# Layer-norm statistics of the second output projection moved from bn_stats on the vector engine to accumulated row sums plus a squared pass on the scalar engine

A Trainium2 kernel in raw Bass, reviewed for correctness before it was run.

## The reference

~~~python
import math
import jax, jax.numpy as jnp
from jax import lax
import numpy as np
D_MODEL = 1024
BATCH = 1
SEQ = 2048
DEPTH = 2
CHUNK = 64
N_A_LAYERS = DEPTH // 2
N_B_LAYERS = DEPTH - N_A_LAYERS
RET_HEADS = D_MODEL // 256
RET_QK_DIM = D_MODEL // RET_HEADS
RET_V_DIM = 2 * D_MODEL // RET_HEADS
RET_WIDTH = RET_HEADS * RET_V_DIM
RET_IN = 2 * D_MODEL + 2 * RET_WIDTH
ROPE_BASE = 10000.0
SWA_HEADS = 16
SWA_KV_HEADS = 4
SWA_GROUP = SWA_HEADS // SWA_KV_HEADS
SWA_HEAD_DIM = D_MODEL // SWA_HEADS
SWA_WIDTH = SWA_HEADS * SWA_HEAD_DIM
SWA_IN = 2 * SWA_WIDTH
KV_WIDTH = 2 * SWA_KV_HEADS * SWA_HEAD_DIM
WINDOW = 128
WINDOW_CHUNKS = WINDOW // CHUNK
BAND = WINDOW_CHUNKS * CHUNK
REL_BUCKETS = 32
REL_MAX_DIST = 128
DN_ALPHA = (2 * DEPTH) ** 0.25
DN_BETA = (8 * DEPTH) ** -0.25
LN_EPS = 1e-5
GN_EPS = 1e-5
NEG_INF = -1e30
kernel_name = "yoco_retention_swa_sink_hybrid"
def rope(t, pos):
    half = t.shape[-1] // 2
    freqs = ROPE_BASE ** (-jnp.arange(half, dtype=jnp.float32) / half)
    ang = pos[:, None].astype(jnp.float32) * freqs[None, :]
    cos = jnp.cos(ang)[None, :, None, :]
    sin = jnp.sin(ang)[None, :, None, :]
    t1, t2 = t[..., :half], t[..., half:]
    return jnp.concatenate([t1 * cos - t2 * sin, t1 * sin + t2 * cos], axis=-1)
def t5_bucket(rp):
    nb = REL_BUCKETS // 2
    max_exact = nb // 2
    n = jnp.abs(rp)
    large = max_exact + (jnp.log(jnp.maximum(n, 1).astype(jnp.float32) / max_exact)
                         / math.log(REL_MAX_DIST / max_exact) * (nb - max_exact)).astype(jnp.int32)
    large = jnp.minimum(large, nb - 1)
    return jnp.where(rp > 0, nb, 0) + jnp.where(n < max_exact, n, large)
def post_norm(res, out, g, b):
    z = DN_ALPHA * res.astype(jnp.float32) + out.astype(jnp.float32)
    mu = z.mean(-1, keepdims=True)
    var = jnp.square(z - mu).mean(-1, keepdims=True)
    z = (z - mu) * lax.rsqrt(var + LN_EPS) * g.astype(jnp.float32) + b.astype(jnp.float32)
    return z.astype(res.dtype)
def retention_layer(x, w_in, w_out, pos):
    bsz, s, _ = x.shape
    nc = s // CHUNK
    h = x @ w_in
    q, k, v, g = jnp.split(h, [D_MODEL, 2 * D_MODEL, 2 * D_MODEL + RET_WIDTH], axis=-1)
    q = rope(q.reshape(bsz, s, RET_HEADS, RET_QK_DIM).astype(jnp.float32), pos)
    k = rope(k.reshape(bsz, s, RET_HEADS, RET_QK_DIM).astype(jnp.float32), pos) * RET_QK_DIM ** -0.5
    v = v.reshape(bsz, s, RET_HEADS, RET_V_DIM).astype(jnp.float32)
    def chunks(t):
        return t.reshape(bsz, nc, CHUNK, RET_HEADS, -1).transpose(0, 3, 1, 2, 4)
    qc, kc, vc = chunks(q), chunks(k), chunks(v)
    log_g = jnp.log(1.0 - jnp.exp2(-5.0 - jnp.arange(RET_HEADS, dtype=jnp.float32)))
    idx = jnp.arange(CHUNK)
    diff = idx[:, None] - idx[None, :]
    dec = jnp.where(diff >= 0, jnp.exp(log_g[:, None, None] * jnp.maximum(diff, 0).astype(jnp.float32)), 0.0)
    att = jnp.einsum('bhncd,bhnmd->bhncm', qc, kc) * dec[None, :, None]
    inner = jnp.einsum('bhncm,bhnme->bhnce', att, vc)
    xi = jnp.exp(log_g[:, None] * (idx + 1).astype(jnp.float32))[None, :, :, None]
    zeta = jnp.exp(log_g[:, None] * (CHUNK - 1 - idx).astype(jnp.float32))[None, :, :, None]
    g_chunk = jnp.exp(log_g * CHUNK)[None, :, None, None]
    def step(state, inp):
        qn, kn, vn = inp
        cross = jnp.einsum('bhcd,bhde->bhce', qn, state) * xi
        state = state * g_chunk + jnp.einsum('bhcd,bhce->bhde', kn * zeta, vn)
        return state, cross
    init = jnp.zeros((bsz, RET_HEADS, RET_QK_DIM, RET_V_DIM), jnp.float32)
    _, cross = lax.scan(step, init, (qc.transpose(2, 0, 1, 3, 4), kc.transpose(2, 0, 1, 3, 4), vc.transpose(2, 0, 1, 3, 4)))
    r = inner + cross.transpose(1, 2, 0, 3, 4)
    mu = r.mean(-1, keepdims=True)
    var = jnp.square(r - mu).mean(-1, keepdims=True)
    r = (r - mu) * lax.rsqrt(var + GN_EPS)
    r = r.transpose(0, 2, 3, 1, 4).reshape(bsz, s, RET_WIDTH).astype(x.dtype)
    return (jax.nn.silu(g) * r) @ w_out
def band_chunks(t, nc):
    bsz = t.shape[0]
    tc = t.reshape(bsz, nc, CHUNK, SWA_KV_HEADS, SWA_HEAD_DIM)
    tp = jnp.pad(tc, ((0, 0), (WINDOW_CHUNKS - 1, 0), (0, 0), (0, 0), (0, 0)))
    return jnp.concatenate([tp[:, w:w + nc] for w in range(WINDOW_CHUNKS)], axis=2)
def swa_layer(x, w_in, w_out, sinks, k_band, v_band, bias, key_valid):
    bsz, s, _ = x.shape
    nc = s // CHUNK
    h = x @ w_in
    q, gate = jnp.split(h, 2, axis=-1)
    q = q.reshape(bsz, nc, CHUNK, SWA_KV_HEADS, SWA_GROUP, SWA_HEAD_DIM) * SWA_HEAD_DIM ** -0.5
    sc = jnp.einsum('bncvgd,bnkvd->bvgnck', q, k_band, preferred_element_type=jnp.float32)
    sc = sc + bias[None, :, :, None]
    sc = jnp.where(key_valid[:, None, :], sc, NEG_INF)
    sink = sinks.astype(jnp.float32).reshape(1, SWA_KV_HEADS, SWA_GROUP, 1, 1, 1)
    m = jnp.maximum(sc.max(-1, keepdims=True), sink)
    p = jnp.exp(sc - m)
    p = p / (p.sum(-1, keepdims=True) + jnp.exp(sink - m))
    o = jnp.einsum('bvgnck,bnkvd->bncvgd', p.astype(v_band.dtype), v_band)
    o = o.reshape(bsz, s, SWA_WIDTH)
    return (o * jax.nn.silu(gate)) @ w_out
def setup_inputs(seed: int = 0) -> dict:
    key = jax.random.key(seed)
    ks = jax.random.split(key, 10)
    x = jax.random.normal(ks[0], (BATCH, SEQ, D_MODEL), jnp.float32)
    ret_w_in = jax.random.normal(ks[1], (N_A_LAYERS, D_MODEL, RET_IN), jnp.float32) * D_MODEL ** -0.5
    ret_w_out = jax.random.normal(ks[2], (N_A_LAYERS, RET_WIDTH, D_MODEL), jnp.float32) * (RET_WIDTH ** -0.5 * DN_BETA)
    swa_w_in = jax.random.normal(ks[3], (N_B_LAYERS, D_MODEL, SWA_IN), jnp.float32) * D_MODEL ** -0.5
    swa_w_out = jax.random.normal(ks[4], (N_B_LAYERS, SWA_WIDTH, D_MODEL), jnp.float32) * (SWA_WIDTH ** -0.5 * DN_BETA)
    swa_w_kv = jax.random.normal(ks[5], (D_MODEL, KV_WIDTH), jnp.float32) * D_MODEL ** -0.5
    swa_sinks = jax.random.normal(ks[6], (N_B_LAYERS, SWA_HEADS), jnp.float32) * 0.5
    rel_bias_table = jax.random.normal(ks[7], (REL_BUCKETS, SWA_HEADS), jnp.float32) * 0.5
    ln_gain = 1.0 + 0.02 * jax.random.normal(ks[8], (DEPTH, D_MODEL), jnp.float32)
    ln_bias = 0.02 * jax.random.normal(ks[9], (DEPTH, D_MODEL), jnp.float32)
    return {"x": x, "ret_w_in": ret_w_in, "ret_w_out": ret_w_out, "swa_w_in": swa_w_in,
            "swa_w_out": swa_w_out, "swa_w_kv": swa_w_kv, "swa_sinks": swa_sinks,
            "rel_bias_table": rel_bias_table, "ln_gain": ln_gain, "ln_bias": ln_bias}
def reference(x, ret_w_in, ret_w_out, swa_w_in, swa_w_out, swa_w_kv, swa_sinks, rel_bias_table, ln_gain, ln_bias):
    bsz, s, _ = x.shape
    nc = s // CHUNK
    pos = jnp.arange(s)
    qi = jnp.arange(CHUNK)[:, None]
    kk = jnp.arange(BAND)[None, :]
    rel = kk - (WINDOW_CHUNKS - 1) * CHUNK - qi
    bias = rel_bias_table[t5_bucket(rel)].astype(jnp.float32)
    bias = bias.transpose(2, 0, 1).reshape(SWA_KV_HEADS, SWA_GROUP, CHUNK, BAND)
    key_chunk = jnp.arange(nc)[:, None] + jnp.arange(BAND)[None, :] // CHUNK - (WINDOW_CHUNKS - 1)
    key_valid = key_chunk >= 0
    k_band = v_band = None
    for i in range(DEPTH):
        if i < N_A_LAYERS:
            out = retention_layer(x, ret_w_in[i], ret_w_out[i], pos)
        else:
            if i == N_A_LAYERS:
                kv = x @ swa_w_kv
                k_sh, v_sh = jnp.split(kv, 2, axis=-1)
                k_band = band_chunks(k_sh.reshape(bsz, s, SWA_KV_HEADS, SWA_HEAD_DIM), nc)
                v_band = band_chunks(v_sh.reshape(bsz, s, SWA_KV_HEADS, SWA_HEAD_DIM), nc)
            j = i - N_A_LAYERS
            out = swa_layer(x, swa_w_in[j], swa_w_out[j], swa_sinks[j], k_band, v_band, bias, key_valid)
        x = post_norm(x, out, ln_gain[i], ln_bias[i])
    return x
_drawn_inputs = setup_inputs
def setup_inputs(seed=0):
    import zlib
    import numpy as np
    out = dict(_drawn_inputs(seed))
    spreads = {}
    factors = {'swa_sinks': 35.358, 'rel_bias_table': 4.176}
    for name, (base, spread) in spreads.items():
        noise = np.random.default_rng([zlib.crc32(name.encode()), seed]).standard_normal(out[name].shape)
        drawn = base * np.exp(spread * noise) if base else spread * noise
        out[name] = __import__('jax').numpy.asarray(drawn.astype(out[name].dtype))
    for name, factor in factors.items():
        out[name] = (out[name] * factor).astype(out[name].dtype)
    return out
~~~

## The kernel before

This version passed the check below.

Parts that the change does not touch are left out, as marked.

~~~python
from contextlib import ExitStack
import numpy as np
import concourse.bass as bass
from concourse import mybir
ALU = mybir.AluOpType
ACT = mybir.ActivationFunctionType
AX = mybir.AxisListType
F32 = mybir.dt.float32
F32R = mybir.dt.float32r
P = 128
D = 1024
SEQ = 2048
SB = 512
HT = SB // 2
NS = SEQ // SB
NT = SB // P
KD = D // P
RH, RQ, RV = 4, 256, 512
RW = RH * RV
CHUNK = 64
NCH = SB // CHUNK
HEADS, KVH, HD = 16, 4, 64
KVC = KVH * HD
BAND = 128
NREL = 192
BUCKETS, MAX_DIST = 32, 128
ALPHA = 4.0 ** 0.25
EPS = 1e-5
NEG_INF = -1e30
DECAY = [1.0 - 2.0 ** (-5 - h) for h in range(RH)]
STATE_DECAY = [float(d ** P) for d in DECAY]
VG_ORDER = ("P1", "P2", "P6", "P5", "P7", "P4", "P3")
OUT_ORDER = ("P1", "P2", "P6", "P5", "P7", "P3", "P4")
ORDER = {"vg": VG_ORDER, "ro": OUT_ORDER, "so": OUT_ORDER}
IN_X = ("P1", "P6", "P7", "P4")
OPENS = ("P1", "P2", "P5")
RAW_B = {"P1": (0, 0), "P2": (1, 0), "P3": (1, 1)}
T_INDEX = {"P6": 0, "P5": 1, "P4": 2, "P7": 3}
VG_SLOT = {"P1": 0, "P2": 2, "P6": 3, "P5": 4, "P7": 5, "P4": 6, "P3": 7}
RO_SLOT = {"P1": 0, "P2": 1, "P6": 2, "P5": 3, "P7": 0, "P3": 1, "P4": 2}
SO_SLOT = {"P1": 2, "P2": 1, "P6": 6, "P5": 4, "P7": 3, "P3": 7, "P4": 5}
PAIRS = []
# ... lines 43 to 51 left out
NP = len(PAIRS)
HEAD = 18
VG = 4
RO, KV = 72, 100
Q0, Q1, G0, G1, SO = 104, 108, 112, 116, 120
assert NP == 134
INC = [{"vg": 2, "ro": 2, "so": 2, "kv": (2, 1, 1, 2)[i]}.get(kind, 4) for kind, _, _, i in PAIRS]
CUM = [sum(INC[:p]) for p in range(NP + 1)]
def used(g):
    return g // NP * CUM[NP] + CUM[g % NP + 1] if g >= 0 else 0
def by_bank(s, p):
    return s == NS - 1 and p >= SO + 10
def full(s, p, m):
    if by_bank(s, p):
        return s * CUM[NP] + CUM[p - PAIRS[p][3]] + 2 * (m + 1)
    return s * CUM[NP] + CUM[p] + m + 1
def bank_of(q, j):
    return j if q in IN_X else 2 + j
X_BANKS, Y_BANKS = 0, 1
FILLS = [[p for p, (_, _, q, i) in enumerate(PAIRS) if i == 0 and (q is None or (q in IN_X) == (c == X_BANKS))]
         for c in range(2)]
def prior(s, p, m):
# ... lines 74 to 76 left out
    return 2 * (s * len(FILLS[c]) + n) - int(in_turn and m % 2 == 0)
def emptied(s, p, m):
    c = m // 2
    return 2 * (s * len(FILLS[c]) + FILLS[c].index(p)) + m % 2 + 1
def first_pair(kind, h, q):
    return PAIRS.index((kind, h, q, 0))
HS, LS = 4, 5
AHEAD, LOAD_AHEAD = 3, 4
KEPT_IN = {}
KEPT = sorted(KEPT_IN)
# ... lines 87 to 92 left out
LOADED, KEEPS, SPLITS = [], [], []
# ... lines 94 to 99 left out
T_SETS = 28
RO_SET, SO_SET = 16, 24
T_PLAN = [(0, 0, -1, 1), (1, 1, -1, 1), (2, 2, -1, 2), (3, 3, -1, 2), (4, 0, 8, 11), (5, 1, 9, 13), (6, 2, 10, 14),
# ... lines 103 to 106 left out
T_BUF = [b for _, b, _, _ in T_PLAN]
T_NTH = [T_BUF[:i + 1].count(T_BUF[i]) for i in range(T_SETS)]
UNITS = [(0, c) for c in range(NCH)] + [(1, c) for c in range(NCH)]
NU = len(UNITS)
STEPS = NU + 3
# ... lines 112 to 119 left out
RO_PARTS = [("P1", 0), ("P1", 1), ("P2", 0), ("P2", 1), ("P6", 0), ("P6", 1), ("P5", 0), ("P5", 1),
            ("P7", 0), ("P7", 1), ("P3", 0), ("P3", 1), ("P4", 0), ("P4", 1)]
RO_SPLITS = {61: 0, 63: 1, 65: 2, 76: 3, 78: 4, 80: 5, 81: 6, 82: 7, 85: 8, 86: 9, 87: 10, 89: 11, 90: 12, 92: 13}
RO_SUMS = {67: "S3A", 70: "S3B", 71: "S2A", 73: "S4A", 74: "S1A", 79: "S2B", 81: "S1B", 83: "S4B"}
S3A, S3B, S2A, S4A, S1A, S2B, S1B, S4B = range(1, 9)
SO_SPLITS = {SO - 2: (0,), SO - 1: (1, 2), SO + 1: (3,), SO + 3: (4,), SO + 4: (5,), SO + 6: (6,), SO + 7: (7,)}
TURN_BANK = (4, 6, 7, 4)
X_LOADS = (SO + 3, SO + 6, SO + 9, SO + 11)
NEXT_SUMS = (Q0, Q0 + 1, Q0 + 2, Q0 + 3)
SUM_LOADS = {SO + 10: 1, SO + 12: 0, 1: 2, 3: 3}
# ... lines 130 to 132 left out
def build(nc, a):
    with ExitStack() as ctx:
        base = [(nc.sbuf_base + 31) // 32 * 32]
        def at(name, shape, off, dt=F32):
            return nc.alloc_sbuf_tensor_at(name, shape, dt, offset=off)
        def reserve(nbytes):
            off = base[0]
            base[0] += (nbytes + 31) // 32 * 32
            assert base[0] <= nc.sbuf_usable_end, base[0]
            return off
        def sb(name, shape, dt=F32):
            return at(name, shape, reserve(4 * int(np.prod(shape[1:]))), dt)
        KB = 1024
        X = reserve(64 * KB)
# ... lines 147 to 157 left out
        R = reserve(32 * KB)
# ... lines 159 to 162 left out
        QR = reserve(8 * KB)
# ... lines 164 to 167 left out
        ST = reserve(8 * KB)
# ... lines 169 to 179 left out
        W = reserve(LS * 4 * KB)
        stage = at("stage", [P, LS, 2, 512], W)
        w_lo = at("w_lo", [P, LS, 2, 512], W, F32R)
        Z = reserve(16 * KB)
        v_raw = at("v_raw", [P, NT, RV], Z)
        v_lo = at("v_lo", [P, NT, RV], Z, F32R)
        v_hi = at("v_hi", [P, NT, RV], Z + 8 * KB, F32R)
        r_out = at("r_out", [P, NT, RV], Z + 8 * KB)
        z = at("z", [P, NT, D], Z)
        xbuf_first = at("xbuf_first", [P, KD, SB], Z)
        G = reserve(8 * KB)
        sg = at("sg", [P, NT, RV], G)
        gb = at("gb", [P, 2, D], G)
        table = at("table", [BUCKETS, HEADS], G)
        onehot = at("onehot", [BUCKETS, NREL], G + 1 * KB)
        brow = sb("brow", [HEADS, NREL])
        state = sb("state", [P, 2, 2, RV])
        QT, KT = reserve(4 * KB), reserve(4 * KB)
        qrT = at("qrT", [P, 2, SB], QT)
        krT = at("krT", [P, 2, SB], KT)
        sum_hi = [at(f"sum_hi{i}", [P, 4, HT], off, F32R) for i, off in enumerate((QT, KT))]
        kk_hi = sb("kk_hi", [P, 2, RQ], F32R)
        kk_lo = sb("kk_lo", [P, 2, RQ], F32R)
        att = sb("att", [P, P])
        att_hi = sb("att_hi", [P, 2, P], F32R)
        att_lo = sb("att_lo", [P, 2, P], F32R)
        cs = sb("cs", [P, 4, SB])
        ident = sb("ident", [P, P])
        mask = sb("mask", [P, P])
        kcar = sb("kcar", [P, KVH, CHUNK])
        vcar = sb("vcar", [P, KVC])
        sink = sb("sink", [P, 8])
        half = sb("half", [P, 1])
        fence = sb("fence", [P, 1])
        stats = sb("stats", [P, 4, 2, 6])
        mv = sb("mv", [P, 4, 2])
        ve = sb("ve", [P, 4])
        rstd = sb("rstd", [P, 4])
        nmr = sb("nmr", [P, 4])
        lowest = sb("lowest", [P, 4])
        rsum = sb("rsum", [P, 4])
        rinv = sb("rinv", [P, 2, 4])
        accs = ctx.enter_context(nc.psum_tensor("accs", [P, 4, 512], F32))
        acc = [accs[:, m, :] for m in range(4)]
        bank = [None] * 4 + [ctx.enter_context(nc.psum_tensor(f"bank{i}", [P, 512], F32)) for i in range(4, 8)]
        def signal(name):
            return ctx.enter_context(nc.semaphore(name))
        w_loaded = [signal(f"w_loaded{i}") for i in range(LS)]
        w_hi_made, w_split, products = signal("w_hi_made"), signal("w_split"), signal("products")
        x_free, y_free = signal("x_free"), signal("y_free")
        acc_free = [x_free, x_free, y_free, y_free]
        rope_loaded = signal("rope_loaded")
        x_loaded = [signal(f"x_loaded{w}") for w in range(4)]
        res_loaded = [signal(f"res_loaded{t}") for t in range(NT)]
        gb_loaded, kv_moved = signal("gb_loaded"), signal("kv_moved")
        stored = [signal(f"stored{i}") for i in range(2)]
# ... lines 236 to 247 left out
        x_summed, xs_hi, xs_split = signal("x_summed"), signal("xs_hi"), signal("xs_split")
        r_summed, ro_hi, ro_split = signal("r_summed"), signal("ro_hi"), signal("ro_split")
        o_summed, so_hi, so_split = signal("o_summed"), signal("so_hi"), signal("so_split")
        turned, r_copied = signal("turned"), signal("r_copied")
        x1_turned, x1_hi_made, x1_split = signal("x1_turned"), signal("x1_hi_made"), signal("x1_split")
        q_roped, k_roped = signal("q_roped"), signal("k_roped")
        q_hi_made, q_split = signal("q_hi_made"), signal("q_split")
        v_hi_made, v01_split = signal("v_hi_made"), signal("v01_split")
        gate_made = signal("gate_made")
        state_hi_made, state_split = signal("state_hi_made"), signal("state_split")
        scored, ret_ready = signal("scored"), signal("ret_ready")
        r_full, dstate_full, state_ready = signal("r_full"), signal("dstate_full"), signal("state_ready")
        var_ready, rstd_ready, nmr_ready = signal("var_ready"), signal("rstd_ready"), signal("nmr_ready")
        r_normed, gated, z_normed = signal("r_normed"), signal("gated"), signal("z_normed")
        ln_dve, ln_pool = signal("ln_dve"), signal("ln_pool")
        carried, carry_saved = signal("carried"), signal("carry_saved")
        s_full, s_read, p_exped = signal("s_full"), signal("s_read"), signal("p_exped")
        lowest_ready = signal("lowest_ready")
        p_inv, p_normed, pT_full, pT_copied = signal("p_inv"), signal("p_normed"), signal("pT_full"), signal("pT_copied")
        o_full, o_copied = signal("o_full"), signal("o_copied")
        gT_made = signal("gT_made")
        og_pool, og_dve = signal("og_pool"), signal("og_dve")
        dve_chain, pool_chain = signal("dve_chain"), signal("pool_chain")
        const_loaded, ident_loaded, table_loaded = signal("const_loaded"), signal("ident_loaded"), signal("table_loaded")
        bias_made, bias_copied, bias_spread = signal("bias_made"), signal("bias_copied"), signal("bias_spread")
        init_done = signal("init_done")
        w_in, w_out, w_sout = a["ret_w_in"][0], a["ret_w_out"][0], a["swa_w_out"][0]
        w_qk = w_in[:, 0:2 * D].rearrange("(k p) (c h n) -> p k c h n", p=P, c=2, h=RH)
        w_vg = w_in[:, 2 * D:].rearrange("(u k p) (j h n) -> p u k j h n", p=P, u=2, j=2, h=RH)
        w_ro = w_out.rearrange("(u k p) (j n) -> p u k j n", p=P, u=2, j=2)
        w_so = w_sout.rearrange("(u k p) (j n) -> p u k j n", p=P, u=2, j=2)
# ... lines 279 to 284 left out
        REP = CHUNK * NREL
# ... lines 286 to 337 left out
        SO_PARTS = [("P1", 2, lambda: o_part(0, 0, 4), 0, 4), ("P2", 1, lambda: o_part(0, 4, 6), 0, 2),
# ... lines 339 to 341 left out
        X_SUM_SLOT = (3, 4, 5, 7)
        SUM_PART = (3, 0, 1, 2)
# ... lines 344 to 362 left out
        def _(sp):
# ... lines 364 to 400 left out
            def store(s, t):
                sp.wait_ge(ln_dve, 8 * s + NT + t + 1)
                if s == NS - 1 and t < NT - 1:
                    sp.wait_ge(ln_pool, t + 1)
# ... lines 405 to 432 left out
            for s in range(NS):
                for p in range(NP):
# ... lines 435 to 456 left out
                    H = RH * s + h
# ... lines 458 to 510 left out
        def _(pe):
# ... lines 512 to 700 left out
            def attend(s, k):
                if k < NU:
# ... lines 703 to 706 left out
                    if c == 0:
                        for m in range(4):
                            pe.wait_ge(acc_free[m], emptied(s, Q1 if g else Q0, m))
                    need(pe, s_read, NU * s + k)
                    for i in range(4):
# ... lines 712 to 739 left out
            for s in range(NS):
                for p in range(NP):
                    kind = PAIRS[p][0]
                    h, j = divmod(p, HEAD)
                    H = RH * s + h
# ... lines 745 to 782 left out
        def _(act):
            copy = nc.scalar.activation
            def make_hi(g):
# ... lines 786 to 789 left out
                wait_kept(act, g - HS)
                copy(w_hi[:, g % HS], stage[:, g % LS], ACT.Copy).then_inc(w_hi_made, 1)
            def empty(s, p, m, dst, func=ACT.Copy, scale=1.0, last=None):
                act.wait_ge(products, full(s, p if last is None else last, m))
                src = acc[m].rearrange("p (c q) -> p c q", q=CHUNK) if len(dst.shape) == 3 else acc[m]
                return copy(dst, src, func, scale=scale)
            def split_x(s, w):
                act.wait_ge(x_loaded[w], 16 * (s + 1))
                if s > 0:
                    act.wait_ge(products, used((s - 1) * NP + SO + (3 if w < 2 else 5)))
                copy(x_pair(w, 0), x_rows_of(s, w), ACT.Copy).then_inc(x_hi, 1)
            def split_x_sum(n):
                act.wait_ge(x_summed, (2, 3, 1, 4)[n])
                copy(xs[:, X_SUM_SLOT[n], 0], first_x_sum(n), ACT.Copy).then_inc(xs_hi, 1)
            def next_sum_hi(s, n):
                act.wait_ge(parts_summed, s + 1)
                if n == 0:
                    act.wait_ge(scored, 16 * (s + 1))
                if n > 1:
                    act.wait_ge(sums_stored[n % 2], 64 * s + 32)
                copy(sum_hi[n % 2][:], parts[SUM_PART[n]][:], ACT.Copy).then_inc(sums_hi, 1)
            def split_ro(s, n):
                q, b = RO_PARTS[n]
# ... lines 813 to 830 left out
                else:
                    act.wait_ge(r_copied, 16 * (s + 1))
                    act.wait_ge(products, used(s * NP + RO + 11))
                copy(ro_dest(n, 0), ro_source(n), ACT.Copy).then_inc(ro_hi, 1)
            def split_so(s, n):
                q = SO_PARTS[n][0]
# ... lines 837 to 843 left out
                elif q in ("P6", "P5", "P7", "P3"):
                    act.wait_ge(o_summed, 4 * s + {"P6": 2, "P5": 3, "P7": 1, "P3": 4}[q])
                    act.wait_ge(products, used(s * NP + SO - 1))
                    act.wait_ge(o_full, NU * (s + 1))
                else:
                    act.wait_ge(og_dve, 3 * (s + 1))
                    act.wait_ge(o_full, NU * (s + 1))
                copy(hi, src, ACT.Copy).then_inc(so_hi, 1)
            def state_to_hi(H, t):
                s, h = divmod(H, RH)
# ... lines 854 to 861 left out
                need(act, r_full, n)
                copy(st_hi[:], state[:, h % 2], ACT.Copy).then_inc(state_hi_made, 1)
            def norm_r(H, t):
                act.wait_ge(nmr_ready, 4 * H + t + 1)
                copy(r_out[:, t, :], bank[5][:], ACT.Identity, bias=nmr[:, t:t + 1],
                     scale=rstd[:, t:t + 1]).then_inc(r_normed, 1)
            def copy_r(H, t):
                s, h = divmod(H, RH)
                if t == 0:
                    if s == 0:
                        wait_stored(act, last_set(h))
                    elif h < 2:
                        act.wait_ge(so_split, 8 * s)
                    else:
                        act.wait_ge(x_split, 4 * (s + 1))
                act.wait_ge(turned, 4 * H + t + 1)
                copy(rT[:, 4 * h:4 * h + 4, t * P:(t + 1) * P],
                     bank[TURN_BANK[t]][:].rearrange("p (e n) -> p e n", e=4), ACT.Copy).then_inc(r_copied, 1)
            def norm_last_z(t):
                act.wait_ge(nmr_ready, 16 * NS + t + 1)
                copy(z[:, t, 512:D], z[:, t, 512:D], ACT.Identity, bias=nmr[:, t:t + 1],
                     scale=rstd[:, t:t + 1]).then_inc(z_normed, 1)
            def turn_x1_hi(s, t):
                for g in range(2):
                    u = 2 * t + g
                    act.wait_ge(x1_turned, 8 * s + u + 1)
                    if t == 0:
                        act.wait_ge(products, used(s * NP + RO + 23))
                    copy(x1_hi[:, 4 * g:4 * g + 4, t * P:(t + 1) * P],
                         bank[4 + u % 4][:].rearrange("p (e n) -> p e n", e=4), ACT.Copy).then_inc(x1_hi_made, 1)
            for w in range(4):
                split_x(0, w)
                if w < AHEAD:
                    make_hi(w)
            for s in range(NS):
                for p in range(NP):
                    g = s * NP + p
                    h, j = divmod(p, HEAD)
                    H = RH * s + h
                    hi_behind = h < RH - 1 and j == VG + 9 or p in (VG + 3, VG + 5, RO + 8, KV - 1, KV + 2, KV + 3, Q0 + 3)
                    if first_step(p) is None and not hi_behind:
                        make_hi(g + AHEAD)
                    if p == 0 and s > 0:
                        split_x(s, 2)
                        split_x(s, 3)
                    if h < RH and j < VG:
                        if h > 0 and j == 0:
                            state_to_hi(H - 1, 3)
                            norm_r(H - 1, 2)
                        if h > 0 and j == 2:
                            norm_r(H - 1, 3)
                        if h > 0 and j == 3:
                            copy_r(H - 1, 0)
                            copy_r(H - 1, 1)
                        if s == 0 and h == 0 and j == 3:
                            split_x_sum(0)
                            split_x_sum(1)
                        if j == 3:
                            need(act, scored, 4 * H)
                            if h == 0:
                                wait_sums_stored(act, s, (0,))
                            act.wait_ge(products, full(s, p, 1))
                            copy(qrT[:], accs[:, 0:2, :], ACT.Copy).then_inc(x_free, 2)
                    if h < RH and j >= VG:
                        v = j - VG
# ... lines 927 to 932 left out
                        if v == 1:
# ... lines 934 to 937 left out
                            need(act, dstate_full, 8 * H)
                            act.wait_ge(products, full(s, p, 1))
                            copy(v_raw[:, 0:2, :], accs[:, 0:2, :], ACT.Copy).then_inc(x_free, 2)
                        if v == 3:
                            act.wait_ge(q_roped, H + 1)
                            copy(qr_hi[:], qrT[:], ACT.Copy).then_inc(q_hi_made, 1)
                            if h == 0:
                                make_hi(g + AHEAD)
                        if v == 4:
                            act.wait_ge(y_free, emptied(s, first_pair("vg", h, "P2"), 3))
                            need(act, turned, 4 * H)
                            if h == 0:
                                need(act, stored[1], 32 * s)
                            copy(v_hi[:, 0:2, :], v_raw[:, 0:2, :], ACT.Copy).then_inc(v_hi_made, 1)
                        if v == 5:
                            need(act, gated, 4 * H)
# ... lines 954 to 958 left out
                            if h == 0:
                                make_hi(g + AHEAD)
                            act.wait_ge(products, full(s, p, 1))
                            copy(sg[:, 0:2, :], accs[:, 0:2, :], ACT.Copy).then_inc(x_free, 2)
                        if v == 8:
                            state_to_hi(H, 1)
                            norm_r(H, 0)
                        if v == 9:
                            for i in range(2):
                                empty(s, p, i, sg[:, 2 + i, :]).then_inc(acc_free[i], 1)
                            if h < RH - 1:
                                make_hi(g + AHEAD)
                        if v == 10:
                            act.wait_ge(y_free, emptied(s, first_pair("vg", h, "P5"), 3))
                            copy(sg[:, 2:4, :], sg[:, 2:4, :], ACT.Silu).then_inc(gate_made, 1)
                        if v == 11:
                            state_to_hi(H, 2)
                            norm_r(H, 1)
                            act.wait_ge(products, full(s, p, 1))
                            copy(v_hi[:, 2:4, :], accs[:, 0:2, :], ACT.Copy).then_inc(v_hi_made, 1)
                        if v == 13:
                            act.wait_ge(y_free, emptied(s, first_pair("vg", h, "P3"), 3))
                            copy(sg[:, 0:2, :], sg[:, 0:2, :], ACT.Silu).then_inc(gate_made, 1)
                    if p == RO:
                        state_to_hi(H - 1, 3)
# ... lines 984 to 1002 left out
                    if p == KV + 2:
                        act.wait_ge(products, full(s, KV + 3, 0))
                        for e in range(2):
                            rows = slice(e * HD, (e + 1) * HD)
                            cp = copy(kT[rows, e, CHUNK:], acc[0][rows, :], ACT.Copy)
                        cp.then_inc(acc_free[0], 1)
                        make_hi(g + AHEAD)
                        make_hi(g + AHEAD + 1)
                    if s + 1 < NS and p in NEXT_SUMS[:2]:
                        next_sum_hi(s, NEXT_SUMS.index(p))
                    if p in (Q0 + 3, Q1 + 3):
# ... lines 1014 to 1017 left out
                        for m in (0, 1):
                            empty(s, p - 3, m, qT[:, :, 4 * c + m, :], scale=-HD ** -0.5, last=p)\
                                .then_inc(acc_free[m], 1)
                    if p == Q0 + 3:
                        make_hi(g + AHEAD)
                    for k in range(STEPS):
# ... lines 1024 to 1026 left out
                        if 0 <= u < NU:
                            act.wait_ge(pT_full, NU * s + u + 1)
                            need(act, o_full, NU * s + u - 1)
                            copy(prT[:, u % 2, :], bank[5][:], ACT.Copy).then_inc(pT_copied, 1)
                        u = k - 3
                        if 0 <= u < NU:
# ... lines 1033 to 1047 left out
                        if p == G0 + 3 and step_place(k)[1] == 0:
# ... lines 1049 to 1051 left out
                            for m in range(4):
                                empty(s, G0, m, sgT[:, :, m, :], ACT.Silu, last=p).then_inc(acc_free[m], 1)
                    if s + 1 < NS and p in NEXT_SUMS[2:]:
                        next_sum_hi(s, NEXT_SUMS.index(p))
                    if p == G1 + 3:
                        for m in range(4):
                            empty(s, G1, m, sgT[:, :, 4 + m, :], ACT.Silu, last=p).then_inc(acc_free[m], 1)
                    for n in SO_SPLITS.get(p, ()):
                        split_so(s, n)
# ... lines 1061 to 1066 left out
        def _(dve):
            chain = [0]
            sub, add = ALU.subtract, ALU.add
            def mark(ins):
                chain[0] += 1
                ins.then_inc(dve_chain, 1)
            def link(ins):
                mark(ins)
                dve.wait_ge(dve_chain, chain[0])
# ... lines 1076 to 1116 left out
            def variance(i, parts):
                nc.vector.tensor_copy(fence[:], half[:])
                link(nc.vector.bn_aggr(mv[:, i, :], parts))
                nc.vector.tensor_scalar(ve[:, i:i + 1], mv[:, i, 1:2], EPS, None, add).then_inc(var_ready, 1)
            def minus_mean(n, i):
                dve.wait_ge(rstd_ready, n + 1)
# ... lines 1123 to 1127 left out
            def rope_k_products(H):
                s, h = divmod(H, RH)
                dve.wait_ge(products, full(s, h * HEAD + 3, 3))
                dve.wait_ge(rope_loaded, 16 * (H + 1))
                need(dve, r_full, 4 * H)
# ... lines 1133 to 1135 left out
                mark(nc.vector.tensor_tensor(k_tmp[:], accs[:, 2:4, :], both(3), ALU.mult))
                nc.vector.tensor_tensor(krT[:], accs[:, 2:4, :], both(2), ALU.mult).then_inc(y_free, 2)
            def rope_k_sums(H):
                s, h = divmod(H, RH)
                dve.wait_ge(y_free, emptied(s, h * HEAD, 3))
                nc.vector.tensor_tensor(krT[:, 0, :], krT[:, 0, :], k_tmp[:, 1, :], sub)
                nc.vector.tensor_tensor(krT[:, 1, :], krT[:, 1, :], k_tmp[:, 0, :], add).then_inc(k_roped, 1)
            def rope_q_products(H):
                s, h = divmod(H, RH)
                dve.wait_ge(x_free, emptied(s, h * HEAD, 1))
                need(dve, r_full, 4 * H)
                link(nc.vector.tensor_tensor(q_tmp[:], qrT[:], both(1), ALU.mult))
                mark(nc.vector.tensor_tensor(qrT[:], qrT[:], both(0), ALU.mult))
            def rope_q_sums():
                dve.wait_ge(dve_chain, chain[0])
                nc.vector.tensor_tensor(qrT[:, 0, :], qrT[:, 0, :], q_tmp[:, 1, :], sub)
                nc.vector.tensor_tensor(qrT[:, 1, :], qrT[:, 1, :], q_tmp[:, 0, :], add).then_inc(q_roped, 1)
            def ro_sum(s, name):
                def do(out_, x, y, op, copied):
# ... lines 1155 to 1203 left out
            def after_retain(H, t):
                s, h = divmod(H, RH)
                n = 4 * H + t
                def new_state(d):
# ... lines 1208 to 1214 left out
                    else:
                        dve.wait_ge(state_ready, 2 * n + d - 1)
                        nc.vector.scalar_tensor_tensor(
                            out=state[:, h % 2, d, :], in0=state[:, h % 2, d, :], scalar=STATE_DECAY[h],
                            in1=bank[6 + d][:], op0=ALU.mult, op1=add).then_inc(state_ready, 1)
                early = h == RH - 1 and t == NT - 1
                if early:
# ... lines 1222 to 1224 left out
                variance(t, stats[:, t, 0:1, :])
                for d in range(int(early), 2):
                    new_state(d)
                if t + 1 < NT:
                    evacuate_score(H, t + 1)
                minus_mean(24 * s + 4 * h + t, t)
                if t + 1 < NT:
                    state_to_lo(H, t + 1)
            def z_and_acc(q, t, c, n):
                m = bank_of(q, t % 2)
                zs, ps = z[:, t:t + n, c * 512:(c + 1) * 512], accs[:, m:m + n, :]
                return (zs, ps) if n > 1 else (z[:, t, c * 512:(c + 1) * 512], acc[m])
            def onto_z(s, p, q, t, c, n=2):
                dve.wait_ge(products, full(s, p, t % 2 + n - 1))
                zs, ps = z_and_acc(q, t, c, n)
                nc.vector.scalar_tensor_tensor(out=zs, in0=zs, scalar=ALPHA, in1=ps,
                                               op0=ALU.mult, op1=add).then_inc(acc_free[bank_of(q, 0)], n)
            def more_z(s, p, q, before, t, c, n=2):
                m = bank_of(before, t % 2 + n - 1)
                dve.wait_ge(products, full(s, p, t % 2 + n - 1))
                dve.wait_ge(acc_free[m], emptied(s, first_pair(PAIRS[p][0], 0, before), m))
                zs, ps = z_and_acc(q, t, c, n)
                nc.vector.tensor_tensor(zs, zs, ps, add).then_inc(acc_free[bank_of(q, 0)], n)
            def half_stats(s, kind, q, t, c):
                m = bank_of(q, t % 2)
                dve.wait_ge(acc_free[m], emptied(s, first_pair(kind, 0, q), m))
                mark(nc.vector.bn_stats(stats[:, t, c, :], z[:, t, c * 512:(c + 1) * 512]))
            def output_sums(s, kind, p):
                first = RO if kind == "ro" else SO
                n = 4 if kind == "ro" else 2
                i = p - first
                if i == n + (2 if kind == "ro" else 0):
                    for t in range(2):
                        if kind == "ro":
                            dve.wait_ge(res_loaded[t], 16 * (s + 1))
                    onto_z(s, first + n - 1, "P1", 0, 0)
                if i == 2 * n:
                    more_z(s, first + 2 * n - 1, "P2", "P1", 0, 0)
                if i == 5 * n:
                    more_z(s, first + 5 * n - 1, "P7", "P5", 2, 1)
                if i == (2 * n + 1 if kind == "ro" else 5 * n):
                    for t in range(2):
                        half_stats(s, kind, "P2", t, 0)
                if i == 3 * n:
                    onto_z(s, first + 3 * n - 1, "P6", 0, 1)
                if i == 4 * n:
                    for t in (2, 3):
                        if kind == "ro":
                            dve.wait_ge(res_loaded[t], 16 * (s + 1))
                    onto_z(s, first + 4 * n - 1, "P5", 2, 1)
                if i == 5 * n + 1:
                    for t in (2, 3):
                        half_stats(s, kind, "P7", t, 1)
                if i == 6 * n - 1:
                    for t in range(2):
                        more_z(s, first + 6 * n - 1, "P3", "P6", t, 1, 1)
                if i == 7 * n - 1:
                    for t in (2, 3):
                        onto_z(s, first + 7 * n - 1, "P4", t, 0, 1)
            def ln_begin(s, w, t):
                kind = "so" if w else "ro"
                half_stats(s, kind, "P3" if t < 2 else "P4", t, int(t < 2))
                dve.wait_ge(dve_chain, chain[0])
                variance(t, stats[:, t])
            def ln_centre(t):
                link(nc.vector.scalar_tensor_tensor(out=z[:, t, 0:512], in0=z[:, t, 0:512], scalar=mv[:, t, 0:1],
                                                    in1=gb[:, 0, 0:512], op0=sub, op1=ALU.mult))
            def ln_scale(t):
                nc.vector.scalar_tensor_tensor(out=z[:, t, 0:512], in0=z[:, t, 0:512], scalar=rstd[:, t:t + 1],
                                               in1=gb[:, 1, 0:512], op0=ALU.mult, op1=add).then_inc(ln_dve, 1)
            def ln_gain(t):
                mark(nc.vector.scalar_tensor_tensor(out=z[:, t, :], in0=z[:, t, :], scalar=mv[:, t, 0:1],
                                                    in1=gb[:, 0, :], op0=sub, op1=ALU.mult))
            def ln_bias(s, w, t):
                dve.wait_ge(dve_chain, chain[0])
                dve.wait_ge(rstd_ready, 24 * s + 16 + NT * w + t + 1)
                nc.vector.scalar_tensor_tensor(out=z[:, t, :], in0=z[:, t, :], scalar=rstd[:, t:t + 1],
                                               in1=gb[:, 1, :], op0=ALU.mult, op1=add).then_inc(ln_dve, 1)
            def ln_step(s, t):
                dve.wait_ge(gb_loaded, 32 * (2 * s + 2))
                if t == 0:
                    ln_begin(s, 1, 0)
                ln_gain(t)
                if t + 1 < NT:
                    ln_begin(s, 1, t + 1)
                ln_bias(s, 1, t)
            def ln_two_tiles(s, w, t, g=None):
                dve.wait_ge(gb_loaded, 32 * (2 * s + w + 1))
                ln_begin(s, w, t)
                ln_gain(t)
                ln_begin(s, w, t + 1)
                ln_bias(s, w, t)
                if g is not None:
                    make_lo(g)
                ln_gain(t + 1)
                ln_bias(s, w, t + 1)
            def last_norm(s):
                n = 24 * s + 16 + NT
                def summed(t):
                    if t < 2:
# ... lines 1325 to 1375 left out
            dve.wait_ge(bias_made, 1)
            nc.vector.tensor_scalar(brow[:], bank[7][0:HEADS, 0:NREL], -1.0, None, ALU.mult).then_inc(bias_copied, 1)
            dve.wait_ge(init_done, 3)
            dve.wait_ge(const_loaded, 48)
            link(nc.vector.tensor_scalar(sink[:], sink[:], -1.0, None, ALU.mult))
            for s in range(NS):
                for p in range(NP):
                    g = s * NP + p
                    h, j = divmod(p, HEAD)
                    H = RH * s + h
# ... lines 1386 to 1408 left out
                    if h < RH and j >= VG:
# ... lines 1410 to 1421 left out
                        if v == 3:
                            dve.wait_ge(products, full(s, p, 1))
                            dve.wait_ge(x_free, emptied(s, first_pair("vg", h, "P1"), 1))
                            nc.vector.tensor_tensor(v_raw[:, 0:2, :], v_raw[:, 0:2, :], accs[:, 2:4, :], add)\
                                .then_inc(y_free, 2)
# ... lines 1427 to 1438 left out
                        if v == 10:
                            dve.wait_ge(x_free, emptied(s, first_pair("vg", h, "P7"), 1))
                            nc.vector.tensor_tensor(sg[:, 2:4, :], sg[:, 2:4, :], accs[:, 2:4, :], add)\
                                .then_inc(y_free, 2)
# ... lines 1443 to 1447 left out
                        if v == 13:
                            dve.wait_ge(products, full(s, p, 1))
                            dve.wait_ge(x_free, emptied(s, first_pair("vg", h, "P6"), 1))
                            nc.vector.tensor_tensor(sg[:, 0:2, :], sg[:, 0:2, :], accs[:, 2:4, :], add)\
                                .then_inc(y_free, 2)
# ... lines 1453 to 1479 left out
                    if p == KV + 1:
                        nc.vector.tensor_copy(kT[:, :, 0:CHUNK], kcar[:]).then_inc(carried, 1)
                        dve.wait_ge(products, full(s, KV, 0))
                        nc.vector.tensor_copy(vt[:].rearrange("p (m t) n -> p m (t n)", m=2), accs[:, 2:4, :])\
                            .then_inc(y_free, 2)
                    if p == KV + 2:
                        dve.wait_ge(products, full(s, KV + 3, 1))
                        for e in range(2):
                            rows = slice(e * HD, (e + 1) * HD)
# ... lines 1489 to 1559 left out
        def _(pool):
# ... lines 1561 to 1640 left out
            for s in range(NS):
                for p in range(NP):
                    h, j = divmod(p, HEAD)
                    H = RH * s + h
# ... lines 1645 to 1720 left out
def kernel(x, ret_w_in, ret_w_out, swa_w_in, swa_w_out, swa_w_kv, swa_sinks, rel_bias_table, ln_gain, ln_bias):
# ... lines 1722 to 1730 left out
    aps = {n: nc.dram_tensor(n, v.shape, mybir.dt.from_np(v.dtype), kind="ExternalInput").ap()
           for n, v in arrays.items()}
    aps["bias_rep"] = nc.dram_tensor("bias_rep", (HEADS * CHUNK * NREL,), F32, kind="Internal").ap()
    aps["t_prep"] = nc.dram_tensor("t_prep", (T_SETS, P, 4, 512), F32, kind="Internal").ap()
    aps["w_cache"] = nc.dram_tensor("w_cache", (max(len(KEPT), 1), 2, P, 2, 512), F32, kind="Internal").ap()
    aps["x_sums"] = nc.dram_tensor("x_sums", (4, 2, P, 4, HT), F32, kind="Internal").ap()
    aps["state_dram"] = nc.dram_tensor("state_dram", (RH, P, 2, RV), F32, kind="Internal").ap()
    aps["out"] = nc.dram_tensor("out", (SEQ, D), F32, kind="ExternalOutput").ap()
# ... lines 1739 to 1742 left out
~~~

## The change

For every strip but the last, the post-norm after the attention output projection no longer runs `bn_stats` over z on the vector engine. The final accumulation into each half of z also emits its row sum through `accum_out`, and `centre` turns the two sums into a mean and a scaled negative mean. The scalar engine then makes one `Square` pass with scale 1/32 and that bias, so its accumulator directly yields the variance. The vector engine only adds epsilon, and the throwaway output of the pass shares memory with `kk_hi` and `kk_lo`, which are idle at that point.

~~~diff
--- before.py
+++ after.py
@@ -197,10 +197,12 @@
         QT, KT = reserve(4 * KB), reserve(4 * KB)
         qrT = at("qrT", [P, 2, SB], QT)
         krT = at("krT", [P, 2, SB], KT)
         sum_hi = [at(f"sum_hi{i}", [P, 4, HT], off, F32R) for i, off in enumerate((QT, KT))]
-        kk_hi = sb("kk_hi", [P, 2, RQ], F32R)
-        kk_lo = sb("kk_lo", [P, 2, RQ], F32R)
+        KK = reserve(4 * KB)
+        kk_hi = at("kk_hi", [P, 2, RQ], KK, F32R)
+        kk_lo = at("kk_lo", [P, 2, RQ], KK + 2 * KB, F32R)
+        squares = at("squares", [P, D], KK)
         att = sb("att", [P, P])
         att_hi = sb("att_hi", [P, 2, P], F32R)
         att_lo = sb("att_lo", [P, 2, P], F32R)
         cs = sb("cs", [P, 4, SB])
@@ -216,8 +218,12 @@
         ve = sb("ve", [P, 4])
         rstd = sb("rstd", [P, 4])
         nmr = sb("nmr", [P, 4])
         lowest = sb("lowest", [P, 4])
+        zsum = sb("zsum", [P, 4, 2])
+        zmean = sb("zmean", [P, 4])
+        zshift = sb("zshift", [P, 4])
+        zsq = sb("zsq", [P, 4])
         rsum = sb("rsum", [P, 4])
         rinv = sb("rinv", [P, 2, 4])
         accs = ctx.enter_context(nc.psum_tensor("accs", [P, 4, 512], F32))
         acc = [accs[:, m, :] for m in range(4)]
@@ -259,8 +265,9 @@
         r_full, dstate_full, state_ready = signal("r_full"), signal("dstate_full"), signal("state_ready")
         var_ready, rstd_ready, nmr_ready = signal("var_ready"), signal("rstd_ready"), signal("nmr_ready")
         r_normed, gated, z_normed = signal("r_normed"), signal("gated"), signal("z_normed")
         ln_dve, ln_pool = signal("ln_dve"), signal("ln_pool")
+        z_shifted, z_squared = signal("z_shifted"), signal("z_squared")
         carried, carry_saved = signal("carried"), signal("carry_saved")
         s_full, s_read, p_exped = signal("s_full"), signal("s_read"), signal("p_exped")
         lowest_ready = signal("lowest_ready")
         p_inv, p_normed, pT_full, pT_copied = signal("p_inv"), signal("p_normed"), signal("pT_full"), signal("pT_copied")
@@ -876,8 +883,13 @@
                         act.wait_ge(x_split, 4 * (s + 1))
                 act.wait_ge(turned, 4 * H + t + 1)
                 copy(rT[:, 4 * h:4 * h + 4, t * P:(t + 1) * P],
                      bank[TURN_BANK[t]][:].rearrange("p (e n) -> p e n", e=4), ACT.Copy).then_inc(r_copied, 1)
+            def square_z(s, t):
+                act.wait_ge(z_shifted, NT * s + t + 1)
+                need(act, z_squared, NT * s + t)
+                copy(squares[:], z[:, t, :], ACT.Square, scale=1.0 / 32, bias=zshift[:, t:t + 1],
+                     accum_out=zsq[:, t:t + 1]).then_inc(z_squared, 1)
             def norm_last_z(t):
                 act.wait_ge(nmr_ready, 16 * NS + t + 1)
                 copy(z[:, t, 512:D], z[:, t, 512:D], ACT.Identity, bias=nmr[:, t:t + 1],
                      scale=rstd[:, t:t + 1]).then_inc(z_normed, 1)
@@ -903,8 +915,13 @@
                         make_hi(g + AHEAD)
                     if p == 0 and s > 0:
                         split_x(s, 2)
                         split_x(s, 3)
+                        square_z(s - 1, 2)
+                        square_z(s - 1, 3)
+                    if p == NP - 1 and s + 1 < NS:
+                        for t in range(2):
+                            square_z(s, t)
                     if h < RH and j < VG:
                         if h > 0 and j == 0:
                             state_to_hi(H - 1, 3)
                             norm_r(H - 1, 2)
@@ -1236,10 +1253,23 @@
                 return (zs, ps) if n > 1 else (z[:, t, c * 512:(c + 1) * 512], acc[m])
             def onto_z(s, p, q, t, c, n=2):
                 dve.wait_ge(products, full(s, p, t % 2 + n - 1))
                 zs, ps = z_and_acc(q, t, c, n)
-                nc.vector.scalar_tensor_tensor(out=zs, in0=zs, scalar=ALPHA, in1=ps,
-                                               op0=ALU.mult, op1=add).then_inc(acc_free[bank_of(q, 0)], n)
+                total = zsum[:, t, c:c + 1] if n == 1 and s < NS - 1 else None
+                nc.vector.scalar_tensor_tensor(out=zs, in0=zs, scalar=ALPHA, in1=ps, op0=ALU.mult, op1=add,
+                                               accum_out=total).then_inc(acc_free[bank_of(q, 0)], n)
+            def more_z_sum(s, p, q, t, c):
+                dve.wait_ge(products, full(s, p, t % 2))
+                zs, ps = z_and_acc(q, t, c, 1)
+                nc.vector.scalar_tensor_tensor(out=zs, in0=zs, scalar=1.0, in1=ps, op0=ALU.mult, op1=add,
+                                               accum_out=zsum[:, t, c:c + 1]).then_inc(acc_free[bank_of(q, 0)], 1)
+            def centre(s, t):
+                for q in ("P2", "P3") if t < 2 else ("P7", "P4"):
+                    m = bank_of(q, t % 2)
+                    dve.wait_ge(acc_free[m], emptied(s, first_pair("so", 0, q), m))
+                link(nc.vector.tensor_scalar(zmean[:, t:t + 1], zsum[:, t, 0:1], zsum[:, t, 1:2], 1.0 / D, add, ALU.mult))
+                nc.vector.tensor_scalar(zshift[:, t:t + 1], zmean[:, t:t + 1], -1.0 / 32, None, ALU.mult)\
+                    .then_inc(z_shifted, 1)
             def more_z(s, p, q, before, t, c, n=2):
                 m = bank_of(before, t % 2 + n - 1)
                 dve.wait_ge(products, full(s, p, t % 2 + n - 1))
                 dve.wait_ge(acc_free[m], emptied(s, first_pair(PAIRS[p][0], 0, before), m))
@@ -1252,18 +1282,25 @@
             def output_sums(s, kind, p):
                 first = RO if kind == "ro" else SO
                 n = 4 if kind == "ro" else 2
                 i = p - first
+                row_sums = kind == "so" and s < NS - 1
                 if i == n + (2 if kind == "ro" else 0):
                     for t in range(2):
                         if kind == "ro":
                             dve.wait_ge(res_loaded[t], 16 * (s + 1))
                     onto_z(s, first + n - 1, "P1", 0, 0)
-                if i == 2 * n:
+                if i == 2 * n and row_sums:
+                    for t in range(2):
+                        more_z_sum(s, first + 2 * n - 1, "P2", t, 0)
+                elif i == 2 * n:
                     more_z(s, first + 2 * n - 1, "P2", "P1", 0, 0)
-                if i == 5 * n:
+                if i == 5 * n and row_sums:
+                    for t in (2, 3):
+                        more_z_sum(s, first + 5 * n - 1, "P7", t, 1)
+                elif i == 5 * n:
                     more_z(s, first + 5 * n - 1, "P7", "P5", 2, 1)
-                if i == (2 * n + 1 if kind == "ro" else 5 * n):
+                if i == (2 * n + 1 if kind == "ro" else 5 * n) and not row_sums:
                     for t in range(2):
                         half_stats(s, kind, "P2", t, 0)
                 if i == 3 * n:
                     onto_z(s, first + 3 * n - 1, "P6", 0, 1)
@@ -1271,17 +1308,25 @@
                     for t in (2, 3):
                         if kind == "ro":
                             dve.wait_ge(res_loaded[t], 16 * (s + 1))
                     onto_z(s, first + 4 * n - 1, "P5", 2, 1)
-                if i == 5 * n + 1:
+                if i == 5 * n + 1 and not row_sums:
                     for t in (2, 3):
                         half_stats(s, kind, "P7", t, 1)
-                if i == 6 * n - 1:
+                if i == 6 * n - 1 and row_sums:
+                    for t in range(2):
+                        more_z_sum(s, first + 6 * n - 1, "P3", t, 1)
+                    for t in range(2):
+                        centre(s, t)
+                elif i == 6 * n - 1:
                     for t in range(2):
                         more_z(s, first + 6 * n - 1, "P3", "P6", t, 1, 1)
                 if i == 7 * n - 1:
                     for t in (2, 3):
                         onto_z(s, first + 7 * n - 1, "P4", t, 0, 1)
+                    if row_sums:
+                        for t in (2, 3):
+                            centre(s, t)
             def ln_begin(s, w, t):
                 kind = "so" if w else "ro"
                 half_stats(s, kind, "P3" if t < 2 else "P4", t, int(t < 2))
                 dve.wait_ge(dve_chain, chain[0])
@@ -1299,15 +1344,21 @@
                 dve.wait_ge(dve_chain, chain[0])
                 dve.wait_ge(rstd_ready, 24 * s + 16 + NT * w + t + 1)
                 nc.vector.scalar_tensor_tensor(out=z[:, t, :], in0=z[:, t, :], scalar=rstd[:, t:t + 1],
                                                in1=gb[:, 1, :], op0=ALU.mult, op1=add).then_inc(ln_dve, 1)
+            def add_epsilon(s, t):
+                dve.wait_ge(z_squared, NT * s + t + 1)
+                nc.vector.tensor_scalar(ve[:, t:t + 1], zsq[:, t:t + 1], EPS, None, add).then_inc(var_ready, 1)
             def ln_step(s, t):
                 dve.wait_ge(gb_loaded, 32 * (2 * s + 2))
                 if t == 0:
-                    ln_begin(s, 1, 0)
-                ln_gain(t)
-                if t + 1 < NT:
-                    ln_begin(s, 1, t + 1)
+                    add_epsilon(s, 0)
+                if t + 1 < NT and t < 2:
+                    add_epsilon(s, t + 1)
+                mark(nc.vector.scalar_tensor_tensor(out=z[:, t, :], in0=z[:, t, :], scalar=zmean[:, t:t + 1],
+                                                    in1=gb[:, 0, :], op0=sub, op1=ALU.mult))
+                if t == 2:
+                    add_epsilon(s, 3)
                 ln_bias(s, 1, t)
             def ln_two_tiles(s, w, t, g=None):
                 dve.wait_ge(gb_loaded, 32 * (2 * s + w + 1))
                 ln_begin(s, w, t)
~~~

## The check

The check is the build for the chip, then a run in the instruction-level simulator with its race detector on. The run must end, and the outputs must be finite and agree with the reference within bounds. The ways it can end:

A. it passes
B. a data race: two accesses to the same memory (SBUF, PSUM or DRAM) that nothing orders, a PSUM bank conflict among them
C. a semaphore race: a wait that different increments can meet, or an increment or clear that is not ordered with a wait and can change what the wait sees
D. deadlock or hang: instructions wait on each other for ever, whether the build finds the cycle, the simulator stops, or the run times out
E. NaN or inf turns up in an output or on the way
F. wrong values: finite, but they differ from the reference by more than the check allows
G. a read of memory that was never written or still holds another tile's data, or an access out of bounds
H. the build refuses the kernel: no space, an operand or instruction that the hardware rules do not allow, or a check of the builder such as low-precision accumulation
I. the chip stops the program with an error

## The review, before the run

**z on the vector engine (least trusted).** The old `more_z` took a `before` argument and waited on this engine's own earlier store: `dve.wait_ge(acc_free[m], emptied(s, first_pair(PAIRS[p][0], 0, before), m))`. The new `more_z_sum` waits only on `products`, then reads and rewrites the same z half. With n = 2 the pairs are:
- P1 → P2, tiles 0 and 1, half 0. P1 is stored at SO+2 and P2 is added at SO+4, waiting on products of SO+3. P1 is in the X banks and P2 in Y, so PE need not see P1's `x_free` before finishing SO+3; P6 at SO+4 is the first to need it. The weights of SO+3 were split at about vector step SO, before the P1 store. The visible code offers no indirect order.
- P5 → P7, tiles 2 and 3, half 1. P5 is stored at SO+6+2 and P7 is added at SO+10. P7 fills X after P6 was emptied (step SO+6), so its `products` says nothing about P5. Same gap.
- P6 → P3, tiles 0 and 1, half 1. P3 fills Y after P5 was emptied at SO+8, later than P6's store at SO+6. This one is ordered through PE.

Program order alone is not treated as enough elsewhere in this kernel. `new_state` waits on its own `state_ready`, `rope_k_sums` on its own `y_free`, and `ln_bias` on `dve_chain`. The change itself adds `need(act, z_squared, NT * s + t)` just to order two scalar writes to a dump buffer. The Trainium skill's Vector engine page (DVE Perf Modes) also says the drain between operations does not make a same-engine read-after-write safe. A hidden `link` between these steps, or a detector that accepts distant same-engine order, would save it.

**zsum, zmean, zshift.** `centre` waits `acc_free` for P2 and P3, or P7 and P4, which are the final writers of each half. `link` orders zmean before zshift. The `ro` P4 call also writes zsum for s < NS-1; it is overwritten later, after many chain waits. Safe.

**z between the engines.** ACT reads tile t after `z_shifted`. The in-place gain on tile t follows `add_epsilon(s, t)`: 0 and 1 in step 0, 2 in step 1, 3 in step 2. Safe.

**squares over kk.** 4 KB equals kk_hi plus kk_lo. PE's last kk reads of the strip precede the SO products that DVE awaits before `z_shifted`. In the next strip DVE has seen `z_squared` before head 0's kk is likely refilled, though the writer is hidden. Probably safe.

**Counts.** `z_shifted` and `z_squared` rise by 4 per strip in order 0, 1, 2, 3, and the waits are NT*s+t+1. `var_ready` still gains 4 here, so the 24-per-strip numbering holds. `last_norm` keeps bn_stats because `row_sums` is false on the last strip.

**Deadlock.** `square_z(s, 0)` and `square_z(s, 1)` sit at ACT step NP-1 and need DVE step SO+11. Tiles 2 and 3 sit at step 0 of the next strip, after `split_x`, and need DVE step NP-1. ACT has issued `make_hi` before blocking, so DVE's lo splits can proceed. The ACT copies into v_raw and v_hi that wait on stores come later, at VG+1 and VG+4. No cycle found.

**Numerics.** (z/32 − mean/32)² summed over 1024 elements is the centred variance; the mean uses 1/D. Every element of both halves is counted once. Sound.

**Build.** About 128 bytes of SBUF and two semaphores are added. `accum_out` on `scalar_tensor_tensor` with a PSUM operand and op1 = add looks plausible; neither that keyword nor the remaining space is visible here.

Chances: A 37%, B 50%, C 2%, D 3%, E 1%, F 2%, G 1%, H 4%, I 0%.

Forecast: B.

## The result

The version failed with a data race.

~~~text
RaceCondition: Single-core race (core 0)
READ(z_92) without proper synchronization with prior op WRITE(z_92) which is DVE instruction #701, but this READ is only synchronized with DVE instructions through #697.
Prior Instruction I-19941 : DVE TensorScalarPtr out=[dt.float32@z_92_set+2560:[[4096, 128], [1024, 2], [1, 512]]] in=[dt.float32@z_92_set+2560:[[4096, 128], [1024, 2], [1, 512]], 1.4142135623730951, dt.float32@accs_set+1024:[[2048, 128], [1, 1024]]] op0=AluOpType.mult reverse0=False op1=AluOpType.add reverse1=False apply_transpose=False is_tensor_scalar_addr=False is_scalar_tensor_tensor=True is_tensor_tensor_scan=False negate_second_output=False  update:S[y_free]+=2
Current Instruction I-19947 : DVE TensorScalarPtr wait:S[products]>=321 out=[dt.float32@z_92_set+2560:[[4096, 128], [1, 512]], dt.float32@zsum_124_set+5:[[8, 128], [1, 1]]] in=[dt.float32@z_92_set+2560:[[4096, 128], [1, 512]], 1, dt.float32@accs_set:[[2048, 128], [1, 512]]] op0=AluOpType.mult reverse0=False op1=AluOpType.add reverse1=False apply_transpose=False is_tensor_scalar_addr=False is_scalar_tensor_tensor=True is_tensor_tensor_scan=False negate_second_output=False  update:S[x_free]++1
~~~

## The repair

A later version passed the same check. Against the failing version:

~~~diff
--- before.py
+++ after.py
@@ -1251,20 +1251,22 @@
                 m = bank_of(q, t % 2)
                 zs, ps = z[:, t:t + n, c * 512:(c + 1) * 512], accs[:, m:m + n, :]
                 return (zs, ps) if n > 1 else (z[:, t, c * 512:(c + 1) * 512], acc[m])
             def onto_z(s, p, q, t, c, n=2):
                 dve.wait_ge(products, full(s, p, t % 2 + n - 1))
                 zs, ps = z_and_acc(q, t, c, n)
                 total = zsum[:, t, c:c + 1] if n == 1 and s < NS - 1 else None
                 nc.vector.scalar_tensor_tensor(out=zs, in0=zs, scalar=ALPHA, in1=ps, op0=ALU.mult, op1=add,
                                                accum_out=total).then_inc(acc_free[bank_of(q, 0)], n)
-            def more_z_sum(s, p, q, t, c):
+            def more_z_sum(s, p, q, before, t, c):
+                m = bank_of(before, t % 2)
                 dve.wait_ge(products, full(s, p, t % 2))
+                dve.wait_ge(acc_free[m], emptied(s, first_pair("so", 0, before), m))
                 zs, ps = z_and_acc(q, t, c, 1)
                 nc.vector.scalar_tensor_tensor(out=zs, in0=zs, scalar=1.0, in1=ps, op0=ALU.mult, op1=add,
                                                accum_out=zsum[:, t, c:c + 1]).then_inc(acc_free[bank_of(q, 0)], 1)
             def centre(s, t):
                 for q in ("P2", "P3") if t < 2 else ("P7", "P4"):
                     m = bank_of(q, t % 2)
                     dve.wait_ge(acc_free[m], emptied(s, first_pair("so", 0, q), m))
                 link(nc.vector.tensor_scalar(zmean[:, t:t + 1], zsum[:, t, 0:1], zsum[:, t, 1:2], 1.0 / D, add, ALU.mult))
                 nc.vector.tensor_scalar(zshift[:, t:t + 1], zmean[:, t:t + 1], -1.0 / 32, None, ALU.mult)\
@@ -1285,42 +1287,42 @@
                 i = p - first
                 row_sums = kind == "so" and s < NS - 1
                 if i == n + (2 if kind == "ro" else 0):
                     for t in range(2):
                         if kind == "ro":
                             dve.wait_ge(res_loaded[t], 16 * (s + 1))
                     onto_z(s, first + n - 1, "P1", 0, 0)
                 if i == 2 * n and row_sums:
                     for t in range(2):
-                        more_z_sum(s, first + 2 * n - 1, "P2", t, 0)
+                        more_z_sum(s, first + 2 * n - 1, "P2", "P1", t, 0)
                 elif i == 2 * n:
                     more_z(s, first + 2 * n - 1, "P2", "P1", 0, 0)
                 if i == 5 * n and row_sums:
                     for t in (2, 3):
-                        more_z_sum(s, first + 5 * n - 1, "P7", t, 1)
+                        more_z_sum(s, first + 5 * n - 1, "P7", "P5", t, 1)
                 elif i == 5 * n:
                     more_z(s, first + 5 * n - 1, "P7", "P5", 2, 1)
                 if i == (2 * n + 1 if kind == "ro" else 5 * n) and not row_sums:
                     for t in range(2):
                         half_stats(s, kind, "P2", t, 0)
                 if i == 3 * n:
                     onto_z(s, first + 3 * n - 1, "P6", 0, 1)
                 if i == 4 * n:
                     for t in (2, 3):
                         if kind == "ro":
                             dve.wait_ge(res_loaded[t], 16 * (s + 1))
                     onto_z(s, first + 4 * n - 1, "P5", 2, 1)
                 if i == 5 * n + 1 and not row_sums:
                     for t in (2, 3):
                         half_stats(s, kind, "P7", t, 1)
                 if i == 6 * n - 1 and row_sums:
                     for t in range(2):
-                        more_z_sum(s, first + 6 * n - 1, "P3", t, 1)
+                        more_z_sum(s, first + 6 * n - 1, "P3", "P6", t, 1)
                     for t in range(2):
                         centre(s, t)
                 elif i == 6 * n - 1:
                     for t in range(2):
                         more_z(s, first + 6 * n - 1, "P3", "P6", t, 1, 1)
                 if i == 7 * n - 1:
                     for t in (2, 3):
                         onto_z(s, first + 7 * n - 1, "P4", t, 0, 1)
                     if row_sums:
~~~

## Why

**The fault.** `more_z`, which the change bypasses when `row_sums` is true, held the vector engine until its own earlier store into the same half of z had completed: `dve.wait_ge(acc_free[m], emptied(s, first_pair(PAIRS[p][0], 0, before), m))`. The replacement, `more_z_sum(s, p, q, t, c)`, has no `before` argument. Its only wait is `dve.wait_ge(products, full(s, p, t % 2))`, which says that the PE has filled the bank. For P5 → P7 it says nothing of the vector engine's earlier write to `zs`, which the new instruction reads as `in0`.

**Reading the message.**
- The prior instruction writes z at element 2560 = 2·1024 + 512, over two tiles. That is t = 2 and 3, half c = 1. It reads 1024 columns of `accs` from 1024, which are banks 2 and 3, multiplies z by 1.414 (`ALPHA`) and raises `y_free` by 2. This is `onto_z(s, first + 4 * n - 1, "P5", 2, 1)`.
- The current instruction reads and writes z at 2560 over 512 columns. Its accumulator goes to `zsum` element 5 = 2·2 + 1, it reads bank 0, its scalar is 1, and it raises `x_free`. This is `more_z_sum(s, first + 5 * n - 1, "P7", t, 1)` with t = 2.
- The wait is `products` >= 321. By `INC`, the pairs before SO come to 4·(4·4 + 14·2) + 28·2 + 6 + 16·4 = 302. SO+9 then starts at 302 + 9·2 = 320, so `full(0, SO + 9, 0)` = 321. The report is for strip 0, the first of the three that take the new path.

**Order of events.** With n = 2, P5 is stored at vector step SO+8 and P7 is added at SO+10. P5 lies in the Y banks and P7 in the X banks. The PE therefore needs the X banks emptied of P6 before it fills P7, and need not know that Y has been emptied of P5. The P7 add is synchronized with DVE instructions "through #697", and the P5 store is #701. The checker does not count program order on one engine as an order between a write and a later read.

**The repair.** It gives `more_z_sum` the argument `before` and restores the wait on `acc_free[m]` with `emptied(...)`. For P5, `m` is 2 for t = 2 and 3 for t = 3. Both thresholds are crossed by the one `y_free` increment of 2 on the P5 store. The wait therefore holds until that store has completed, so it is a real ordering and a cure, not a silencing of the check.

The three call sites pass "P1", "P5" and "P6". The "P5" argument is the one the report demands. The other two bring back waits the old code had. `zsum`, `centre`, `square_z` and the sharing of `squares` with `kk_hi` and `kk_lo` are unchanged in the repair, and that version passed.

**Not settled.** The P1 → P2 additions come earlier in the same vector stream of strip 0, and the report is not about them. That suggests something in the lines left out orders that pair, but the run does not name it. P6 → P3 comes later than the report and was not reached by it. Whether the repaired P5 wait alone would have passed was not run.

## On a chip

Perhaps not: the Trainium skill's page "VectorE: DVE Perf Modes" measures stale data when one Vector operation reads what the operation just before it wrote with no semaphore between, and says one intervening Vector operation removes the effect. The P7 add comes two vector steps after the P5 store, with a wait on PE products between, but whether another Vector operation runs there is not shown, so harm on a chip is neither shown nor excluded.

## The review in hindsight

The forecast was right, and so was the mechanism. The step that decided it was setting `more_z_sum` beside `more_z`, seeing that the wait on this engine's own store had gone, and then asking for each pair of products whether `products` could carry that order indirectly. For P5 → P7 the review wrote "P7 fills X after P6 was emptied (step SO+6), so its `products` says nothing about P5", and the tool's "only synchronized with DVE instructions through #697" against #701 is that statement in numbers.

One point not borne out: P1 → P2 was listed first and P5 → P7 called the "Same gap". Yet P1 → P2 runs earlier in strip 0 and was not the one reported. The review did allow that "A hidden `link` between these steps" could order it, so this cost nothing in the forecast. It also left 37% on a pass, although the old function spent a wait on exactly this dependency and the kernel treats same-engine order as insufficient in `new_state` and `rope_k_sums`.

## What to carry to other kernels

When a helper is copied to add an output, compare its waits with the original's one by one. A wait on the engine's own earlier increment looks redundant and is easily lost. A semaphore from another engine can stand in for it only if its increment had to come after the earlier write completed, directly or through other waits, and double-buffered banks can break that link: here P7 reused the X banks while the pending write had drained the Y banks. Check each pair of steps separately, since one pair can be ordered by chance and the next not.
